# A change to a kernel

A Trainium2 kernel in Tile. Each change is traced through the code before it is run; then its result is given, and at the end why.

## The inputs

From the reference program:

~~~python
D_MODEL = 1024
BATCH = 1
SEQ = 256
DEPTH = 2
HEAD_DIM = 64
FOX_HEADS = 8
FOX_WIDTH = FOX_HEADS * HEAD_DIM
DIFF_HEADS = 4
DIFF_QK_WIDTH = DIFF_HEADS * 2 * HEAD_DIM
DIFF_V_DIM = 2 * HEAD_DIM
DIFF_V_WIDTH = DIFF_HEADS * DIFF_V_DIM
IN_SPLIT_SIZES = (FOX_WIDTH, FOX_WIDTH, FOX_WIDTH, FOX_HEADS, DIFF_QK_WIDTH, DIFF_QK_WIDTH, DIFF_V_WIDTH, D_MODEL, D_MODEL)
IN_SPLIT_POINTS = tuple(int(p) for p in np.cumsum(IN_SPLIT_SIZES)[:-1])
N_IN = int(sum(IN_SPLIT_SIZES))
FOX_V_OFFSET = 2 * FOX_WIDTH
DIFF_V_OFFSET = 3 * FOX_WIDTH + FOX_HEADS + 2 * DIFF_QK_WIDTH
BLOCK_Q = 128
REL_BUCKETS = 32
REL_MAX_DISTANCE = 128
FGATE_BIAS_INIT = 3.0
D_FF = 2816
N_EXPERTS = 8
TOP_K = 2
D_FF_EXPERT = 3584
LN_EPS = 1e-5
SUBLN_EPS = 1e-5
DEEPNORM_ALPHA = (2.0 * DEPTH) ** 0.25
DEEPNORM_BETA = (8.0 * DEPTH) ** -0.25
N_DENSE = (DEPTH + 1) // 2
N_MOE = DEPTH // 2
kernel_name = 'hybrid_fox_diffattn_deepnorm_moe'
~~~

The reference program's inputs, by name, type and shape:

~~~text
x: float32 [1, 256, 1024]
ln_in_g: float32 [1024]
ln_in_b: float32 [1024]
w_in: float32 [2, 1024, 5128]
b_fgate: float32 [2, 8]
lam_q1: float32 [2, 64]
lam_k1: float32 [2, 64]
lam_q2: float32 [2, 64]
lam_k2: float32 [2, 64]
subln_g: float32 [2, 128]
w_branch_fox: float32 [2, 512, 1024]
w_branch_diff: float32 [2, 512, 1024]
w_out: float32 [2, 1024, 1024]
ln_mix_g: float32 [2, 1024]
ln_mix_b: float32 [2, 1024]
rel_bias: float32 [32, 4]
w_ffn_gate_up: float32 [1, 1024, 5632]
w_ffn_down: float32 [1, 2816, 1024]
w_router: float32 [1, 1024, 8]
w_expert_gate_up: float32 [1, 8, 1024, 7168]
w_expert_down: float32 [1, 8, 3584, 1024]
ln_ffn_g: float32 [2, 1024]
ln_ffn_b: float32 [2, 1024]
~~~

## The kernel

This version passes the check below. Parts that the changes do not touch are left out, as marked.

~~~python
import math
from contextlib import ExitStack
import numpy as np
import concourse.bass as bass
from concourse import mybir
F32 = mybir.dt.float32
F32R = mybir.dt.float32r
BF = mybir.dt.bfloat16
I32 = mybir.dt.int32
AF = mybir.ActivationFunctionType
OP = mybir.AluOpType
AX = mybir.AxisListType.X
D = 1024
# ... lines 14 to 22 left out
EPS = 1e-5
BIG = -1e30
C_FQ, C_FK, C_FV, C_FG = 0, 512, 1024, 1536
C_DQ, C_DK, C_DV, C_GA, C_GB = 1544, 2056, 2568, 3080, 4104
# ... lines 27 to 58 left out
        self.raw, self.size, self.part = raw, size, {"h": [], "l": []}
# ... lines 60 to 64 left out
class Packed:
    half = [slice(0, 64), slice(64, 128)]
    def __init__(self, body, name, place, slots, room, gates, acc, banks, rides=False):
        self.b, self.nc, self.rides = body, body.nc, rides
        self.name, self.place, self.slots, self.room = name, place, slots, room
        self.gates, self.acc = gates, acc
        self.bank, self.out_bank = banks
        self.parts = 128 // slots
# ... lines 73 to 98 left out
    def up_end(self, p, bks, cuts):
        pool, _, _, gtag, gbufs = self.room
# ... lines 101 to 110 left out
        tag, bufs = self.room[1:3]
# ... lines 112 to 136 left out
        nc, half, (pool, _, _, gtag, gbufs) = self.nc, self.half, self.room
# ... lines 138 to 177 left out
    def last(self, keys, ws, st):
        nc, b, half = self.nc, self.b, self.half
# ... lines 180 to 191 left out
        def give(h, t, y):
            cs = slice(h * 512, h * 512 + 512)
# ... lines 194 to 204 left out
    def end(self):
        nc, half = self.nc, self.half
        y = [self.b.row_tile("y", F32R) for _ in range(2)]
        self.b.split(*y, self.dn)
        def f():
            back = [[self.b.got[self.name][1][half[h], t * 128:(t + 1) * 128] for t in range(2)] for h in range(2)]
            for t in range(2):
                bks = [self.out_bank() for _ in half]
                self.b.in_turn([(bk, back[h][t], y[i][half[h]], i == 0, i == 1) for i in range(2) for h, bk in enumerate(bks)])
                for h, bk in enumerate(bks):
                    cs = slice(h * 512, h * 512 + 512)
                    nc.vector.scalar_tensor_tensor(self.acc[t][:, cs], bk, self.gates[t][:, self.place:self.place + 1], self.acc[t][:, cs],
                                                   op0=OP.mult, op1=OP.add)
        self.b.later_on(f)
class Body:
    def __init__(self, ctx, tc, a):
        self.tc, self.nc, self.a = tc, tc.nc, a
        self.const = ctx.enter_context(tc.tile_pool(name="const", bufs=1))
        self.keep = ctx.enter_context(tc.tile_pool(name="keep", bufs=2))
# ... lines 224 to 226 left out
    def side(self, ctx, name):
        return ctx.enter_context(self.tc.tile_pool(name=name, bufs=1, side="right", reuse_waits="tile"))
# ... lines 229 to 241 left out
    def keep_busy(self, n, bank, behind=None):
        with ExitStack() as ctx:
            if behind:
                ctx.enter_context(self.tc.issue_after(behind.ins))
            for _ in range(n):
                self.mm(bank, self.onesb, self.onesb[:, None, :].to_broadcast([128, 4, 128]), True, True)
# ... lines 248 to 251 left out
    def hrow(self, name, dt=F32):
        return self.keep.tile([128, D], dt, name=name, tag="h", bufs=4)
    def weights_in(self, ctx, name, slots, size, parts, part):
        self.wp = self.pp = ctx.enter_context(self.tc.tile_pool(name=name, bufs=1, reuse_waits="tile"))
        self.raws, self.parts = (slots, size), (parts, parts, part)
    def raw(self):
        n, size = self.raws
        return self.wp.tile([128, size], F32, name="raw", tag="raw", bufs=n)
    def load(self, src):
# ... lines 261 to 263 left out
        for i in range(0, n, size):
            raw = self.raw()[:, :size]
            self.loaded = self.nc.sync.dma_start(raw.rearrange("p (a b) -> p a b", b=B), src[:, i // B:(i + size) // B])
            for x, y in zip(self.whole_of, ([raw[:, j:j + B] for j in range(0, size, B)], [self.loaded])):
                x += y
            m = min(size, n // 2)
            out += [(raw[:, j:j + m], slice(i + j, i + j + m)) for j in range(0, size, m)]
        return out
    def piece(self, src, behind=None):
        A, B = src.shape[1], src.shape[2]
        raws = self.load(src)
        each = A * B // 2
        out, made = [], []
        for i in range(A * B // each):
            made.append([self.pp.tile([128, self.parts[2]], F32R, name=p, tag=p, bufs=n) for p, n in zip(("whi", "wlo"), self.parts)])
            out += [[x[:, k * B:(k + 1) * B] for x in made[i]] for k in range(each // B)]
        with ExitStack() as ctx:
            for x in behind or ():
                ctx.enter_context(self.tc.issue_after(x.ins))
            for raw, cs in raws:
                at = slice(cs.start % each, (cs.stop - 1) % each + 1)
                self.parted = self.split(*(x[:, at] for x in made[cs.start // each]), raw)
        return out
# ... lines 287 to 290 left out
            raw = pool.tile([128, PW], F32, name="raw", tag=tag, bufs=bufs)
            self.loaded = self.nc.sync.dma_start(raw[:, :512 * m], w[:, k, 512 * c:512 * (c + m)])
            self.ready[p, k] = Slot(raw, 512 * m, self.loaded)
    def slot(self, src, split=False):
        m, n = src.shape[1:]
        raw = self.raw()
        self.loaded = self.nc.sync.dma_start(raw[:, :m * n].rearrange("p (a b) -> p a b", b=n), src)
        w = Slot(raw, m * n, self.loaded)
        if split:
            for a in range(0, w.size, 1024):
                n = min(1024, w.size - a)
                both = [pool.tile([128, 1024], F32R, name="w" + p, tag="w" + p, bufs=4) for p, pool in (("hi", self.pp), ("lo", self.wp))]
                for p, x in zip("hl", both):
                    w.part[p].append(x)
                self.parted = self.split(both[0][:, :n], both[1][:, :n], raw[:, a:a + n])
        return w
    def tok(self, out, xT, k0, w, t, c0, c1, first, last):
        xh, xl = xT[:2]
        for i, (wh, wl) in enumerate(w):
            h = xh(k0 + i, t)
            self.mm(out, h, wh[:, c0:c1], first and i == 0, False)
            self.mm(out, h, wl[:, c0:c1], False, False)
            self.mm(out, xl(k0 + i, t), wh[:, c0:c1], False, last and i == len(w) - 1)
    def feat(self, out, xT, k0, w, c0):
        xh, xl = xT
        for i, (wh, wl) in enumerate(w):
            h = xh(k0 + i, None)
            self.mm(out, wl[:, c0:c0 + 128], h, i == 0, False)
            self.mm(out, wh[:, c0:c0 + 128], h, False, False)
            self.mm(out, wh[:, c0:c0 + 128], xl(k0 + i, None), False, i == len(w) - 1)
    def feat_wide(self, out, xT, k0, w, c0):
        both = xT[2]
        for i, (wh, wl) in enumerate(w):
            steps = [(out, wh, both(k0 + i)), (out[:, :256], wl, both(k0 + i)[:, :256])]
            for j, (o, part, x) in enumerate(steps if i == 0 else steps[::-1]):
                self.mm(o, part[:, c0:c0 + 128], x, i + j == 0, j == 1 and i == len(w) - 1)
    def summed(self, out, bank, scale=1.0):
        x = self.wk.tile([128, 512], F32, name="sums", tag="sums", bufs=2)
        self.nc.scalar.activation(x, bank, AF.Copy, scale=scale)
# ... lines 330 to 333 left out
    def wide(self, name, gran):
        t = {}
        for part in "hl":
            for half in range(2):
                t[part, half] = gran(name + part + str(half), F32R)
        def get(part):
            def f(kt, tt):
                g = t[part, kt // 4]
                c = (kt % 4) * 256
                if tt is None:
                    return g[:, c:c + 256]
                return g[:, c + tt * 128:c + tt * 128 + 128]
            return f
        return t, (get("h"), get("l"))
    def stream(self, name):
        both = [self.wk.tile([128, 4, 2, 256], F32R, name=f"{name}{half}", tag="hT", bufs=2) for half in range(2)]
        t = {(p, half): both[half][:, :, i] for half in range(2) for i, p in enumerate("hl")}
        def get(part):
            def f(kt, tt):
                g = t[part, kt // 4][:, kt % 4]
                return g if tt is None else g[:, tt * 128:tt * 128 + 128]
            return f
        return t, (get("h"), get("l"), lambda kt: both[kt // 4][:, kt % 4].rearrange("p i s -> p (i s)"))
    def put_T(self, parts, src, tt):
# ... lines 358 to 360 left out
        cut = [(p if len(p.shape) == 3 else p.rearrange("p (k s) -> p k s", s=256))[:, :, tt * 128:(tt + 1) * 128] for p in parts]
        return self.split(cut[0], cut[1], b.rearrange("p (k s) -> p k s", s=128))
    def put_T_first(self, parts, src, tt):
        b = self.tp_bank()
        for i in range(4):
            self.nc.tensor.transpose(b[:, i * 128:(i + 1) * 128], src[:, i * 128:(i + 1) * 128], self.ident)
        cut = [(p if len(p.shape) == 3 else p.rearrange("p (k s) -> p k s", s=256))[:, :, tt * 128:(tt + 1) * 128] for p in parts]
        b3 = b.rearrange("p (k s) -> p k s", s=128)
        first = self.nc.scalar.activation(cut[0], b3, AF.Copy)
        return lambda: (first, self.nc.vector.tensor_sub(cut[1], b3, cut[0].bitcast(F32)))
    def rsqrt(self, v, n):
        nc = self.nc
        y, q, m = (self.keep.tile([128, 4], F32, name=f"rs_{i}", bufs=4)[:, :n] for i in "yqm")
        nc.vector.tensor_scalar(y.bitcast(I32), v.bitcast(I32), -0.5, float(0x5F3759DF), op0=OP.mult, op1=OP.add)
        nc.vector.tensor_scalar(m, v, -0.5, None, op0=OP.mult)
        for _ in range(3):
            if n == 1:
                nc.vector.scalar_tensor_tensor(q, y, m, y, op0=OP.mult, op1=OP.mult)
# ... lines 379 to 381 left out
            nc.vector.scalar_tensor_tensor(y, q, 1.5, y, op0=OP.add, op1=OP.mult)
        return y
    def gb_load(self, g, b, tag):
        nc = self.nc
        out = []
        for ap in (g, b):
            halves = []
            for hf in range(2):
                x = tag[0].tile([128, 512], F32, name="ln_gb", tag=tag[1], bufs=tag[2])
                nc.sync.dma_start(x, bass.AP(tensor=ap.tensor, offset=ap.offset + hf * 512, ap=[[0, 128], [1, 512]]))
                halves.append(x)
            out.append(halves)
        return out
    def ln_tile(self):
        return self.keep.tile([128, 2, 6], F32, name="ln_st", bufs=4)
    def ln_stats(self, r, st, hf):
        self.nc.vector.bn_stats(out=st[:, hf], in_=r[:, hf * 512:(hf + 1) * 512])
    def ln_pair(self, st):
        nc = self.nc
        mv = self.keep.tile([128, 2, 2], F32, name="ln_mv2")
        for t in range(2):
            nc.vector.bn_aggr(out=mv[:, t], in_=st[t])
        ve = self.keep.tile([128, 2], F32, name="ln_ve2")
# ... lines 405 to 410 stand in the diff
        nc.vector.bn_aggr(out=mv, in_=st)
# ... lines 412 to 417 stand in the diff
        for hf in range(2):
            cs = slice(hf * 512, hf * 512 + 512)
            nc.vector.scalar_tensor_tensor(r[:, cs], r[:, cs], mv[:, 0:1], gb[0][hf], op0=OP.subtract, op1=OP.mult)
            self.applied = nc.vector.scalar_tensor_tensor(r[:, cs], r[:, cs], rstd, gb[1][hf], op0=OP.mult, op1=OP.add)
            last = then(hf)
        return last
    def setup(self):
        nc, a, c = self.nc, self.a, self.const
        pool = nc.gpsimd
        self.onesb = self.wk.tile([128, 128], BF, name="onesb", bufs=1)
        pool.memset(self.onesb, 1.0)
        self.one = self.wk.tile([128, 512], F32, name="one", tag="p2", bufs=2)[0:1, 0:128]
        pool.memset(self.one, 1.0)
        idle = self.o_bank()
        self.keep_busy(4, idle)
        gb = self.spread()
        self.keep_busy(3, idle, self.made)
        def pattern(name, shape, dt, base_val, cmp, fill, base, step, mult, tag=None, home=None):
# ... lines 436 to 438 left out
                x = (home or c).tile(shape, dt, name=name, **({"bufs": 1} if home else {}))
            pool.memset(x, base_val)
            pool.affine_select(out=x, in_=x, compare_op=cmp, fill=fill, base=base,
                               pattern=[[step, shape[1]]], channel_multiplier=mult)
# ... lines 443 to 464 left out
        for t in range(2):
            x = self.at.tile([128, 128], F32, name=f"lx{t}", bufs=1)
            pool.memset(x, 0.0)
            self.lx.append(x)
# ... lines 469 to 472 left out
        for n in ("ln_mix_g", "ln_mix_b"):
            x = c.tile([128, 8], F32, name="r" + n)
            pool.dma_start(x, a[n][DEPTH - 1].rearrange("(k p) -> p k", p=128))
            self.wgb.append(x)
        self.rows = c.tile([128, 30], F32, name="rows")
        nc.gpsimd.dma_start(self.rows, a["c_rows"])
        return gb
    def spread(self):
        nc = self.nc
        gb = []
        for i in range(4):
            bk = self.mm_bank() if i < 3 else self.aux_bank()
            self.mm(bk, self.one, self.gb_rows[i % 2][0:1, (i // 2) * 512:(i // 2) * 512 + 512], True, True)
            x = self.wk.tile([128, 512], F32, name="ln_gb", tag="gb", bufs=4)
            self.gb_last = nc.scalar.activation(x, bk, AF.Copy)
            gb.append(x)
        return [[gb[0], gb[2]], [gb[1], gb[3]]]
# ... lines 490 to 510 left out
    def mixer_small(self, l):
# ... lines 512 to 517 left out
        bf = bc(a["b_fgate"][l], 8, "bf")
        lam4 = [bc(a[n][l], 64, n) for n in ("lam_q1", "lam_k1", "lam_q2", "lam_k2")]
        sub = bc(a["subln_g"][l], 128, "sub")
        s2 = self.at.tile([128, 2], F32, name="lam_s", bufs=1)
        for i in range(2):
            nc.vector.tensor_mul(lam4[2 * i], lam4[2 * i], lam4[2 * i + 1])
            nc.vector.tensor_reduce(s2[:, i:i + 1], lam4[2 * i], axis=AX, op=OP.add)
        nc.scalar.activation(s2, s2, AF.Exp)
        neg = self.at.tile([128, 1], F32, name="lam_n", bufs=1)
        nc.vector.scalar_tensor_tensor(neg, s2[:, 1:2], -lam_init, s2[:, 0:1], op0=OP.add, op1=OP.subtract)
        nc.vector.tensor_scalar(sub, sub, 1.0 - lam_init, None, op0=OP.mult)
        return bf, neg, sub
    def forget(self, x):
# ... lines 531 to 534 left out
        nc.vector.scalar_tensor_tensor(e, x, -1.0, x, op0=OP.mult, op1=OP.min)
        nc.scalar.activation(e, e, AF.Exp)
        nc.vector.tensor_scalar(u, e, 1.0, None, op0=OP.add)
        nc.scalar.activation(ln, u, AF.Ln)
        nc.vector.tensor_scalar(w, u, -1.0, None, op0=OP.add)
# ... lines 540 to 543 left out
        nc.vector.scalar_tensor_tensor(x, x, 0.0, ln, op0=OP.min, op1=OP.subtract)
# ... lines 545 to 557 left out
        nc.vector.tensor_scalar(R, chf, r[:, 0:1], r[:, 2:3], op0=OP.mult, op1=OP.add)
        nc.vector.scalar_tensor_tensor(L, cl, r[:, 1:2], R, op0=OP.mult, op1=OP.add)
        nc.vector.tensor_scalar(R, chf, r[:, 3:4], r[:, 5:6], op0=OP.mult, op1=OP.add)
        nc.vector.scalar_tensor_tensor(R, cl, r[:, 4:5], R, op0=OP.mult, op1=OP.add)
        RA = []
        for b in range(2):
            x = self.hrow("cum_RA", F32R).rearrange("p (h k) -> p h k", k=256)
            nc.vector.tensor_tensor(x, R[:, None, :].to_broadcast([128, 4, 256]),
                                    r[:, 6 + 4 * b:10 + 4 * b, None].to_broadcast([128, 4, 256]), op=OP.mult)
            RA.append(x)
# ... lines 568 to 579 left out
    def blocks_T(self, p):
        b = self.tp_bank()
        for i in range(4):
            self.nc.tensor.transpose(b[:, i * 128:(i + 1) * 128], p[:, i * 128:(i + 1) * 128], self.ident)
        pT = self.at.tile([128, 512], F32, name="pT", tag="pT", bufs=2)
        self.nc.scalar.activation(pT, b, AF.Copy)
        return pT
    def mixer(self, l, xT):
        nc, a, tc = self.nc, self.a, self.tc
        w = a["w_in"][l].rearrange("(k p) n -> p k n", p=128)
        with tc.issue_after(self.late[1].ins):
            bf, lamn, sub = self.mixer_small(l)
# ... lines 592 to 598 stand in the diff
                        vps[t, hf] = self.aux_bank() if hf else self.mm_bank()
                    self.tok(vps[t, hf][:, :260], xT, k0, wpc, t, hf * 260, hf * 260 + 260, i == 0, i == 3)
        if l == 0:
            with tc.issue_after(self.made.ins):
                self.setup_bias()
        fg = self.at.tile([128, 2, 8], F32, name="fg", bufs=1)
        for t in range(2):
            v["f", t] = self.at.tile([128, 512], F32, name="fv", tag="v", bufs=4)
            nc.vector.tensor_add(fg[:, t], vps[t, 1][:, 252:260], bf)
            nc.scalar.activation(v["f", t][:, 0:260], vps[t, 0][:, :260], AF.Copy)
            nc.scalar.activation(v["f", t][:, 260:512], vps[t, 1][:, :252], AF.Copy)
        qk = {}
        def proj(nm, c0, scale):
            qk[nm] = self.gran(nm)
            for i in range(2):
                wpc = self.piece(w[:, :, c0 + 256 * i:c0 + 256 * i + 256])
                for j in range(2):
                    b = self.mm_bank()
                    self.feat_wide(b, xT, 0, wpc, j * 128)
                    self.summed(qk[nm][:, (2 * i + j) * 256:(2 * i + j + 1) * 256], b, scale)
                yield
            qk[nm] = qk[nm].rearrange("p (j s) -> p j s", s=256)
        def values():
            dps = {}
            for i in range(2):
                wpc = self.piece(w[:, 4 * i:4 * i + 4, C_DV:C_DV + 512])
                for t in range(2):
                    if i == 0:
                        dps[t] = self.mm_bank()
                    self.tok(dps[t], xT, 4 * i, wpc, t, 0, 512, i == 0, i == 1)
                yield
# ... lines 630 to 632 left out
        def beside(main, side, skip):
            for n, _ in enumerate(main):
                if n >= skip:
                    next(side, None)
            for _ in side:
                pass
        for part in (proj("fq", C_FQ, 0.125), proj("fk", C_FK, 1.0)):
            for _ in part:
                pass
# ... lines 642 to 645 left out
        def y_T(half):
            if half not in yts:
                yts[half] = [self.gran("yT", F32R) for _ in range(2)]
            return yts[half]
        def fox():
            for t in range(2):
# ... lines 652 to 654 left out
                for g in range(t + 1):
                    p3 = []
                    for b in range(2):
                        ps = self.aux_bank()
                        p3.append(ps.rearrange("p (n w) -> p n w", w=kw))
# ... lines 660 to 662 left out
                    rows = [slice(b * 64, b * 64 + 64) for b in range(2)]
# ... lines 664 to 666 left out
                    for b in range(2):
# ... lines 668 to 670 left out
                        for i in range(n):
                            cs = slice(i * kw, (i + 1) * kw)
                            nc.vector.tensor_scalar(p[:, cs], p[:, cs], r[:, i:i + 1], None, op0=OP.mult)
                        ps.append(p)
                    yield
# ... lines 676 to 680 left out
                    yield
                cut = [p.rearrange("p (k s) -> p k s", s=256)[:, :, t * 128:(t + 1) * 128] for p in y_T(0)]
                self.split(*cut, o.rearrange("p (k s) -> p k s", s=128))
        def diff():
            for t in range(2):
                o = self.o_bank()
                kw = 128 * (t + 1)
                for g, n in ([(0, 4)] if t == 0 else [(0, 2), (2, 2)]):
                    pp = []
                    p3 = []
                    for c in range(2):
                        p3.append(self.aux_bank().rearrange("p (n w) -> p n w", w=kw))
# ... lines 693 to 696 left out
                    for c in range(2):
# ... lines 698 to 700 left out
                        if c == 1:
                            nc.vector.tensor_scalar(r[:, :n], r[:, :n], lamn, None, op0=OP.mult)
                        pp.append((p, r))
                    (p1, r1), (p2, r2) = pp
                    for i in range(n):
                        cs = slice(i * kw, (i + 1) * kw)
                        nc.vector.tensor_scalar(p1[:, cs], p1[:, cs], r1[:, i:i + 1], None, op0=OP.mult)
                        nc.vector.scalar_tensor_tensor(p1[:, cs], p2[:, cs], r2[:, i:i + 1], p1[:, cs],
                                                       op0=OP.mult, op1=OP.add)
# ... lines 710 to 716 left out
                    yield
# ... lines 718 to 720 left out
                nc.vector.tensor_reduce(ss, yd.rearrange("p (h e) -> p h e", e=128), axis=AX, op=OP.add)
                nc.vector.tensor_scalar(ss, ss, 1.0 / 128.0, EPS, op0=OP.mult, op1=OP.add)
                rs = self.rsqrt(ss, 4)
                yd3 = yd.rearrange("p (h e) -> p h e", e=128)
                nc.vector.tensor_tensor(yd3, o.rearrange("p (h e) -> p h e", e=128),
                                        rs[:, :, None].to_broadcast([128, 4, 128]), op=OP.mult)
                nc.vector.tensor_tensor(yd3, yd3, sub[:, None, :].to_broadcast([128, 4, 128]), op=OP.mult)
                self.put_T(y_T(1), yd, t)
        gate = {}
        for nm, c0 in (("a", C_GA), ("b", C_GB)):
            for half in range(2):
                gate[nm, half] = self.gran(f"gate{nm}")
        def gating(i):
            for nm, c0 in (("a", C_GA), ("b", C_GB)):
                wpc = self.piece(w[:, :, c0 + 256 * i:c0 + 256 * i + 256])
                x = gate[nm, i // 2][:, (i % 2) * 512:(i % 2) * 512 + 512]
                for j in range(2):
                    b = self.mm_bank()
                    self.feat_wide(b, xT, 0, wpc, j * 128)
                    self.summed(x[:, j * 256:(j + 1) * 256], b)
                nc.scalar.activation(x, x, AF.Tanh, scale=0.5)
                yield
        beside(fox(), (z for part in (proj("dk", C_DK, 1.0), proj("dq", C_DQ, 0.125), values()) for z in part), 0)
        beside(diff(), (z for i in range(4) for z in gating(i)), 0)
        yT = [lambda kt, _, p=p: yts[kt // 4][p][:, (kt % 4) * 256:(kt % 4) * 256 + 256] for p in range(2)]
        mt, mT = self.stream("mT")[:2] if l == DEPTH - 1 else self.wide("mT", self.gran)
        wb = [a[n][l].rearrange("(k p) n -> p k n", p=128) for n in ("w_branch_fox", "w_branch_diff")]
        for i in range(2):
            wpc = [self.piece(wb[j][:, :, 512 * i:512 * i + 512]) for j in range(2)]
            for jp in range(2):
                parts = []
                for br in range(2):
                    b = self.mm_bank()
                    for j in range(2):
                        self.feat(b[:, j * 256:(j + 1) * 256], yT, 4 * br, wpc[br], (2 * jp + j) * 128)
                    m = self.wk.tile([128, 512], F32, name="mrg", tag=("p", "p2")[br], bufs=2)
                    nc.vector.scalar_tensor_tensor(m, gate["ab"[br], i][:, jp * 512:jp * 512 + 512], 1.0, b,
                                                   op0=OP.add, op1=OP.mult)
                    parts.append(m)
                m = parts[0]
                nc.vector.tensor_add(m, m, parts[1])
# ... lines 762 to 764 left out
                nc.scalar.activation(hi, m3, AF.Copy, scale=0.5)
                nc.vector.scalar_tensor_tensor(lo, m3, 0.5, hi.bitcast(F32), op0=OP.mult, op1=OP.subtract)
# ... lines 767 to 772 left out
    def router(self):
# ... lines 774 to 777 left out
        for i, x in enumerate(self.wgb):
            nc.vector.tensor_tensor(both[:, :, i], w3, x[:, :, None].to_broadcast([128, 8, 8]), op=OP.mult)
# ... lines 780 to 786 left out
        nc.vector.tensor_scalar(self.wsum[:, 0:8], b[:, 0:8], -1.0, None, op0=OP.mult)
        nc.vector.tensor_copy(self.wsum[:, 8:16], b[:, 8:16])
    def out_norm(self, h, xT, w, nk, g, b, routed=False):
        gb = self.gb_load(g, b, (self.wk, "gb", 4))
        first = nk % 4
        cuts = ([(0, first)] if first else []) + [(k, 4) for k in range(first, nk, 4)]
        ps, pcs = {}, {}
        r = [self.hrow("h") for _ in range(2)]
        st = [self.ln_tile() for _ in range(2)]
        out = []
        def load(i, hf):
            k0, n = cuts[i]
            pcs[i, hf] = self.piece(w[:, k0:k0 + n, hf * 512:hf * 512 + 512])
        def go(i, hf, t, part=None):
            k0, n = cuts[i]
# ... lines 802 to 804 left out
            last = k0 + z == nk
            self.tok(ps[t, hf], xT, k0 + a, pcs[i, hf][a:z], t, 0, 512, i + a == 0, last)
            if last:
                cs = slice(hf * 512, hf * 512 + 512)
                with self.tc.high_priority():
                    self.nc.vector.scalar_tensor_tensor(r[t][:, cs], h[t][:, cs], ALPHA, ps[t, hf], op0=OP.mult, op1=OP.add)
                    self.ln_stats(r[t], st[t], hf)
        def norm(t):
            if t == 0:
                out.extend(self.stream("hT"))
            return self.ln_apply(r[t], self.ln_scale(st[t]), gb,
                                 lambda hf: self.put_T([out[0][p, hf] for p in "hl"], r[t][:, hf * 512:(hf + 1) * 512], t))
# ... lines 817 to 822 left out
        lgb = self.o_bank() if routed else None
        turned = {}
        def turn(t, hf):
            if not routed:
# ... lines 827 to 832 left out
        def choose(t, hf):
            if not routed:
# ... lines 835 to 838 left out
        behind = {1: [(turn, 0, 0)], 2: [(choose, 0, 0)], 6: [(turn, 0, 1)], 7: [(choose, 0, 1), (turn, 1, 0)],
                  8: [(choose, 1, 0)], 9: [(turn, 1, 1), (choose, 1, 1)]}
        spare = self.mm_bank() if routed else self.o_bank()
        with self.tc.manual_schedule(engines={mybir.EngineType.PE}):
            for i in range(3):
                load(*p[i])
                go(*p[i], 0, 0)
                go(*p[i], 0, 1)
            load(*p[3])
            for n, (i, part, t) in enumerate(((0, 0, 1), (0, 1, 1), (1, 0, 1), (3, 0, 0), (3, 1, 0), (1, 1, 1), (2, 0, 1), (2, 1, 1), (3, 0, 1), (3, 1, 1))):
                go(*p[i], t, part)
                for f, *x in behind.get(n, ()):
# ... lines 851 to 857 stand in the diff
            for t in range(2):
                mv, rstd = self.ln_scale(st[t])
                scales.append((mv, rstd))
                x = self.rt.tile([128, 8], F32, name="lgx", bufs=2)
                self.nc.vector.scalar_tensor_tensor(x, self.wsum[:, 0:8], mv[:, 0:1], lgb[:, 8 * t:8 * t + 8], op0=OP.mult, op1=OP.add)
                self.nc.vector.scalar_tensor_tensor(lg[:, t], x, rstd, self.wsum[:, 8:16], op0=OP.mult, op1=OP.add)
                if t == 0:
                    self.ln_apply(r[t], scales[t], gb, lambda hf: None)
            routing = self.route(lg)
            hot = next(routing)
            with self.tc.issue_after(self.hot_last.ins):
                self.ln_apply(r[1], scales[1], gb, lambda hf: None)
            return r, (hot, routing)
        with self.tc.high_priority():
            self.hold = norm(0)
        self.first, self.late = None, self.hold
        norm(1)
        return r, out[1]
    def ffn(self, xT):
# ... lines 877 to 879 left out
        for i in range(11):
# ... lines 881 to 883 left out
            elif i % 2 == 0:
                for part in "hl":
                    hg[part, i // 2] = self.gran("hf" + part, F32R)
            if i == 0:
                pcs = [self.piece(w[:, :, c0:c0 + 256], self.hold if c0 else None) for c0 in (0, D_FF)]
                for t in range(2):
# ... lines 890 to 898 left out
                    cut = [hg[p, 0].rearrange("p (k s) -> p k s", s=256)[:, 0:2, t * 128:(t + 1) * 128] for p in "hl"]
# ... lines 900 to 902 left out
            for c0, x in ((256 * i, s), (D_FF + 256 * i, u)):
                wpc = self.piece(w[:, :, c0:c0 + 256])
                for j in range(2):
                    bk = self.mm_bank() if x is s else self.aux_bank()
                    self.feat_wide(bk, xT, 0, wpc, j * 128)
# ... lines 908 to 911 left out
            cs = slice((i % 2) * 512, (i % 2) * 512 + 512)
            self.split(hg["h", i // 2][:, cs], hg["l", i // 2][:, cs], s)
# ... lines 914 to 919 left out
    def route(self, lg):
# ... lines 921 to 934 left out
        V.tensor_tensor(eq, eq, self.tri8[:, None].to_broadcast([128, 2, 8, 8]), op=OP.mult)
        V.tensor_add(gt, gt, eq)
        rank = small("rank", [128, 2, 8])
        V.tensor_reduce(rank, gt, axis=AX, op=OP.add)
# ... lines 939 to 944 left out
        V.scalar_tensor_tensor(key, cb[:, 0:8], 8.0, self.rows[:, 14:22], op0=OP.mult, op1=OP.add)
# ... lines 946 to 949 left out
        V.tensor_reduce(place, cmp, axis=AX, op=OP.add)
# ... lines 951 to 953 left out
        def by_place(name, src):
            x = small("bp_t", [128, 8, 8])
            V.tensor_tensor(x, at, src[:, None, :].to_broadcast([128, 8, 8]), op=OP.mult)
            y = small(name, [128, 8])
            V.tensor_reduce(y, x, axis=AX, op=OP.add)
            return y
        eid = by_place("eid", self.iota[:, 0:8])
        eidi = small("eidi", [128, 8], I32)
# ... lines 962 to 966 left out
        V.scalar_tensor_tensor(posm, pb[:, 0:16], 1.0, sel, op0=OP.add, op1=OP.mult)
        V.tensor_scalar(posm, posm, -1.0, None, op0=OP.add)
        V.tensor_copy(cnt, cb[:, 0:8])
        self.keep_busy(14, self.mm_bank(), self.made)
        both = small("pos_t", [128, 2, 8, 8])
        V.tensor_tensor(both, at[:, None].to_broadcast([128, 2, 8, 8]),
                        posm.rearrange("p (t e) -> p t e", e=8)[:, :, None, :].to_broadcast([128, 2, 8, 8]), op=OP.mult)
        pos = small("pos", [128, 2, 8])
        V.tensor_reduce(pos, both, axis=AX, op=OP.add)
# ... lines 976 to 978 left out
        yield hot
        yield eidi
# ... lines 981 to 987 left out
        V.tensor_reduce(s, comb, axis=AX, op=OP.add)
        V.reciprocal(s, s)
        V.tensor_tensor(comb, comb, s[:, :, None].to_broadcast([128, 2, 8]), op=OP.mult)
# ... lines 991 to 994 left out
        overi = small("overi", [128, 8], I32)
# ... lines 996 to 998 left out
        mxi = small("omaxi", [128, 1], I32)
        V.tensor_copy(mxi, mx)
        yield gates, overi, mxi
    def one_hots(self, hot, wants):
        for t in range(2):
            at = 0
            for _, place, first, w in wants:
                x = self.nc.vector.tensor_scalar(hot[:, t, at:at + w], self.iota[:, first:first + w], self.pos[t][:, place:place + 1],
# ... lines 1007 to 1009 left out
    def gather(self, h, wants, bank, hot=None):
# ... lines 1011 to 1017 left out
        xs, cols, at = [], [], 0
        for name, place, first, w in wants:
            cols.append(slice(at, at + w))
            at += w
            if w == 128:
                xs.append([self.hgran("x" + p, F32R).rearrange("p (k s) -> p k s", s=128) for p in "hl"])
            else:
                xs.append(self.wk.tile([128, 8, w], F32, name="xs", tag=f"xs{name}", bufs=1))
        each = min(512 // W, 4)
        groups = [[k0, min(each, KT - k0), None] for k0 in range(0, KT, each)]
        for go in [groups] if whole else [[x] for x in groups]:
            for t in range(2):
                for x in go:
                    k0, n, bk = x
                    if t == 0:
                        x[2] = bk = bank()
                    for i in range(n):
                        self.mm(bk[:, i * W:(i + 1) * W], h[t][:, (k0 + i) * 128:(k0 + i + 1) * 128], hot[:, t],
                                t + i == 0, t == 1 and i == n - 1)
            for k0, n, bk in go:
                self.gathered(xs, wants, cols, bk, k0, n, W)
        for x, (name, place, first, w), cs in zip(xs, wants, cols):
            tb = self.tp_bank()
            rows = [hot[:, t, cs] for t in range(2)]
            if w < 128:
                many = self.row_tile("many")
                for t in range(2):
                    rows[t] = many[:, t * 128:(t + 1) * 128]
                    nc.vector.tensor_copy(rows[t].rearrange("p (a s) -> p a s", s=w),
                                          hot[:, t, None, cs].to_broadcast([128, 128 // w, w]))
# ... lines 1048 to 1059 left out
        for x, (_, _, _, w), cs in zip(xs, wants, cols):
# ... lines 1061 to 1084 left out
    def in_turn(self, products, after=()):
# ... lines 1086 to 1110 left out
    def job(self, wg, wd, name, side, gates, place, acc, banks):
# ... lines 1112 to 1126 left out
        def x(k):
            return [g(k) for g in self.got[name][0]]
# ... lines 1129 to 1156 left out
        def down(i, j):
            first, last = i + j == 0, i == 6 and j == 2
# ... lines 1159 to 1168 left out
        def end():
            ys = []
# ... lines 1171 to 1174 left out
            def f():
                for hf, y in enumerate(ys):
                    cs = slice(hf * 512, hf * 512 + 512)
# ... lines 1178 to 1231 left out
    def moe(self, ctx, h, routing, g, b):
        first, routing = routing
# ... lines 1234 to 1236 left out
        def weights(e):
            sg = wg[bass.ds(e, 1)].rearrange("o (k p) n -> p (o k) n", p=128)
            sd = wd[bass.ds(e, 1)]
            def down(keys, c0=0, n=D):
                (r, s, j), (r1, _, j1) = keys[0], keys[-1]
                if r1 == r:
                    return sd[:, r:r + 128 * s].rearrange("o (p s) n -> p (o s) n", s=s)[:, j:j1 + 1, c0:c0 + n]
                return sd[:, r:r1 + 128 * s].rearrange("o (g p s) n -> p (o g) s n", p=128, s=s)[:, :, j, c0:c0 + n]
            return lambda k0, nk, c0, n: sg[:, k0:k0 + nk, c0:c0 + n], down
        self.banks(ctx, "experts_ps", mm=4, tp=2, aux=2)
        pool = self.pk = self.wk
        self.ahead(self.wp, "raw", RING, self.tiles[:2 * KT - AHEAD] + self.tiles[2 * KT:RING + AHEAD])
# ... lines 1249 to 1257 left out
        def chain(places, banks):
            for k, place in enumerate(places):
# ... lines 1260 to 1265 left out
                if place < 3:
# ... lines 1267 to 1269 left out
                    up, down = self.job(*weights(eid[place]), name, side, gates, place, acc, banks)
                else:
                    tile = Packed(self, name, place, SLOTS[place], (pool, "near", 4, "gsilu", 3), gates, acc, banks)
                    up, down = self.plain_job(*weights(eid[place]), tile, place == places[-1], self.ready if place == 7 else ())
                yield from up
                for n, z in enumerate(down):
                    if n == 4 and k + 1 < len(places) and places[k + 1] in groups:
                        self.gather(h, groups[places[k + 1]], self.tp_bank)
                    yield z
        def merge(x, y, parts, lead):
            i = j = 0
            ends = [(sum(p[0] for p in parts[:n + 1]), sum(p[1] for p in parts[:n + 1])) for n in range(len(parts))]
            at = (0, 0)
            for n, (ex, ey) in enumerate(ends):
                ly = ey - (lead if n == len(ends) - 1 else 0)
                while i < ex or j < ey:
                    if i < ex and (i - at[0]) * (ly - at[1]) <= (j - at[1]) * (ex - at[0]):
                        i += 1
                        yield next(x)
                    else:
                        j += 1
                        yield next(y)
# ... lines 1292 to 1294 left out
        self.gather(h, self.wanted[:1], self.mm_bank, first[:, :, :32])
        def both_chains():
            for i in range(KT):
                if i == 4:
                    self.gather(h, self.wanted[1:], self.mm_bank, first[:, :, 32:])
                yield next(small)
            self.front.close()
            self.pp = self.side(self.later, "parts")
            yield from merge(big, small, MERGE, 4)
        for n, z in enumerate(both_chains()):
# ... lines 1305 to 1307 left out
            if n == 70:
# ... lines 1309 to 1313 left out
                def branch():
                    while self.put_off:
                        self.flush()
                    self.overflow(h, gates, overi, most, weights, eid, acc)
                self.branch = branch
                self.last_st = [self.ln_tile() for _ in range(2)]
            if n == 72:
                order.close()
            if n == 160:
                gb = self.spread_rows(g, b)
            if n == 14:
                with tc.issue_after(self.parted[0].ins):
                    for t in range(2):
                        acc.append(self.hrow(f"acc{t}"))
                        nc.scalar.activation(acc[t], h[t], AF.Copy, scale=ALPHA)
        scales = self.ln_pair(self.last_st)
        for t in range(2):
            def store(hf):
                cs = slice(hf * 512, hf * 512 + 512)
                nc.sync.dma_start(a["out"][t * 128:(t + 1) * 128, cs], acc[t][:, cs])
            self.ln_apply(acc[t], scales[t], gb, store)
    def spread_rows(self, g, b):
# ... lines 1336 to 1338 left out
        gb = [[self.pp.tile([128, 512], F32, name="ln_gb", tag="far", bufs=4) for _ in range(2)] for _ in range(2)]
        for row, xs in zip((g, b), gb):
            for hf, x in enumerate(xs):
                nc.sync.dma_start(x[0:1], row[None, hf * 512:(hf + 1) * 512])
        def f():
            for x in gb[0] + gb[1]:
# ... lines 1345 to 1348 left out
        return gb
    def overflow(self, h, gates, overi, most, weights, eid, acc):
        nc, tc = self.nc, self.tc
        with tc.If(most > 0):
            for place, base in enumerate(SLOTS):
                more = nc.values_load(overi[0:1, place:place + 1], min_val=-S, max_val=S)
                for n in range(2 if place == 7 else 1):
                    with tc.If(more > 128 * n):
                        self.rest(h, self.pos, gates, weights(eid[place]), place, base + 128 * n, acc)
    def rest(self, h, pos, gates, w, place, base, acc):
# ... lines 1359 to 1363 left out
        for t in range(2):
            nc.vector.tensor_scalar(col[:, t:t + 1], pos[t][:, place:place + 1], -float(base), None, op0=OP.add)
# ... lines 1366 to 1368 left out
            hot.append(x)
# ... lines 1370 to 1381 left out
        for c in range(7):
            bks = []
            for c0 in (512 * c, FE + 512 * c):
# ... lines 1385 to 1389 left out
                bks.append(bk)
# ... lines 1391 to 1399 left out
            hT.append(x)
        for hf in range(2):
# ... lines 1402 to 1406 left out
            cs = slice(hf * 512, hf * 512 + 512)
            y = self.row_tile("o_y")
            nc.scalar.activation(y, dn, AF.Copy)
            for t in range(2):
                bk = self.mm_bank()
                self.mm(bk, back[:, t * 128:(t + 1) * 128], y, True, True)
                nc.vector.scalar_tensor_tensor(acc[t][:, cs], bk, gates[t][:, place:place + 1], acc[t][:, cs],
                                               op0=OP.mult, op1=OP.add)
    def run(self):
        with ExitStack() as early, ExitStack() as later, ExitStack() as front:
            with ExitStack() as ctx:
                self.ng = 11
                self.weights_in(ctx, "dense_w", 5, PW, 6, PW // 2)
                self.wk = ctx.enter_context(self.tc.tile_pool(name="dense", bufs=2))
# ... lines 1421 to 1425 left out
            with ExitStack() as ctx:
                self.neh = 7
                self.weights_in(ctx, "experts_w", RING, PW, 0, 0)
                self.wk = ctx.enter_context(self.tc.tile_pool(name="experts", bufs=2, reuse_waits="tile"))
                self.moe(ctx, h, routing, self.a["ln_ffn_g"][1], self.a["ln_ffn_b"][1])
    def dense(self):
        nc, a = self.nc, self.a
        x = a["x"][0]
        self.gb_rows = []
        for n in ("ln_in_g", "ln_in_b"):
            self.gb_rows.append(self.gran("gbr"))
            nc.scalar.dma_start(self.gb_rows[-1][0:1], a[n][None, :])
        xs = []
        for t in range(2):
            r = self.hrow("h")
            nc.sync.dma_start(r, x[t * 128:(t + 1) * 128, :])
            xs.append(r)
# ... lines 1443 to 1462 stand in the diff
            mT, wo = self.mixer(l, hT)
            if l == DEPTH - 1:
                self.tiles = [(p, k) for p in range(len(WIDE)) for k in range(KT)]
                self.ready = {}
                self.ahead(self.side(self.front, "ahead"), "ahead", AHEAD, self.tiles[2 * KT - AHEAD:2 * KT])
            h, hT = self.out_norm(h, mT, wo, KT, a["ln_mix_g"][l], a["ln_mix_b"][l], l == DEPTH - 1)
            if l == 0:
                fT = self.ffn(hT)
                wd = a["w_ffn_down"][0].rearrange("(k p) n -> p k n", p=128)
                h, hT = self.out_norm(h, fT, wd, FK, a["ln_ffn_g"][l], a["ln_ffn_b"][l])
        return h, hT
_INS = ["x", "ln_in_g", "ln_in_b", "w_in", "b_fgate", "lam_q1", "lam_k1", "lam_q2", "lam_k2", "subln_g",
# ... lines 1475 to 1493 left out
~~~

## The check

Each version is built for the chip and then run in the instruction-level simulator with its race detector on. The run must end, and the outputs must be finite and agree with the reference within bounds. A version can fail by a data race, a semaphore race, a deadlock, NaN or inf, wrong values, a read of memory that it has not written, or a refusal by the build. The simulator fills memory that was never written with NaN and refuses most reads of bytes that still belong to an earlier tile. Tile gives a tile its slot at its first write; tiles of one tag take their slots in the order in which the code first writes them, while other ready work may be reordered; a deadlock over slots is found when the kernel is built. The race detector takes semaphore waits and drains, with what follows from them, as order. Queue order serves between TensorE's matmuls and transposes, except in the row-tile case below; on another engine it does not order a compute instruction's write after an earlier compute instruction's read, whatever the distance. It also counts as data races, when nothing orders them, two engines on one PSUM bank and 32-partition quadrant, reads included; two matmuls from different row tiles of one tiling mode into one bank and quadrant; and two Pool instructions in which different Q7 cores both read or both write the same 16 partitions, the cores being counted from each operand's start partition. A wait on an engine's compute instruction covers its earlier compute instructions. Most reads of SBUF or PSUM bytes last written under another tensor's name are refused, padding included.

## Change 1, to the kernel above

~~~diff
--- before.py
+++ after.py
@@ -405,6 +405,32 @@
         nc.vector.tensor_scalar(ve, mv[:, :, 1], EPS, None, op0=OP.add)
         rs = self.rsqrt(ve, 2)
         return [(mv[:, t], rs[:, t:t + 1]) for t in range(2)]
+    def ln_both(self, st):
+        nc = self.nc
+        out = []
+        for t in range(2):
+            mv = self.keep.tile([128, 2], F32, name="ln_mv")
+            nc.vector.bn_aggr(out=mv, in_=st[t])
+            out.append(mv)
+        ves = [self.keep.tile([128, 1], F32, name="ln_ve") for _ in range(2)]
+        for mv, ve in zip(out, ves):
+            nc.vector.tensor_scalar(ve, mv[:, 1:2], EPS, None, op0=OP.add)
+        chains = [self.rsqrt_steps(ve) for ve in ves]
+        for ys in zip(*chains):
+            pass
+        return list(zip(out, ys))
+    def rsqrt_steps(self, v):
+        nc = self.nc
+        y, q, m = (self.keep.tile([128, 4], F32, name=f"rs_{i}", bufs=4)[:, :1] for i in "yqm")
+        nc.vector.tensor_scalar(y.bitcast(I32), v.bitcast(I32), -0.5, float(0x5F3759DF), op0=OP.mult, op1=OP.add)
+        yield y
+        nc.vector.tensor_scalar(m, v, -0.5, None, op0=OP.mult)
+        yield y
+        for _ in range(3):
+            nc.vector.scalar_tensor_tensor(q, y, m, y, op0=OP.mult, op1=OP.mult)
+            yield y
+            nc.vector.scalar_tensor_tensor(y, q, 1.5, y, op0=OP.add, op1=OP.mult)
+            yield y
     def ln_scale(self, st):
         nc = self.nc
         mv = self.keep.tile([128, 2], F32, name="ln_mv")
@@ -412,6 +438,10 @@
         ve = self.keep.tile([128, 1], F32, name="ln_ve")
         nc.vector.tensor_scalar(ve, mv[:, 1:2], EPS, None, op0=OP.add)
         return mv, self.rsqrt(ve, 1)
+    def ln_half(self, r, scale, g, b):
+        mv, rstd = scale
+        self.nc.vector.scalar_tensor_tensor(r, r, mv[:, 0:1], g, op0=OP.subtract, op1=OP.mult)
+        self.applied = self.nc.vector.scalar_tensor_tensor(r, r, rstd, b, op0=OP.mult, op1=OP.add)
     def ln_apply(self, r, scale, gb, then):
         nc = self.nc
         mv, rstd = scale
@@ -592,7 +622,7 @@
         vps = {}
         v = {}
         for i, k0 in enumerate((0, 2, 4, 6)):
-            wpc = self.piece(w[:, k0:k0 + 2, C_FV:C_FV + 520], self.hold if i else self.first)
+            wpc = self.pieces[i] if l == 0 else self.piece(w[:, k0:k0 + 2, C_FV:C_FV + 520], self.hold if i else self.first)
             for t in range(2):
                 for hf in range(2):
                     if i == 0:
@@ -851,7 +881,7 @@
                     if routed and n == 9:
                         self.keep_busy(3, spare)
                     f(*x)
-            self.keep_busy(11 if routed else 3, spare)
+            self.keep_busy(11 if routed else 9, spare)
         if routed:
             scales = []
             lg = self.rt.tile([128, 2, 8], F32, name="lg")
@@ -1443,20 +1473,32 @@
         gb = self.setup()
         tt, hT = self.stream("hT")
         st = [self.ln_tile() for _ in range(2)]
+        w = a["w_in"][0].rearrange("(k p) n -> p k n", p=128)
+        self.pieces = []
+        def weights():
+            k0 = 2 * len(self.pieces)
+            self.pieces.append(self.piece(w[:, k0:k0 + 2, C_FV:C_FV + 520]))
+        def half(t, scale, hf):
+            cs = slice(hf * 512, hf * 512 + 512)
+            self.ln_half(xs[t][:, cs], scale, gb[0][hf], gb[1][hf])
+            return self.put_T_first([tt[p, hf] for p in "hl"], xs[t][:, cs], t)
         with self.tc.manual_schedule(engines={mybir.EngineType.DVE}):
-            for hf in range(2):
-                self.ln_stats(xs[0], st[0], hf)
             for t in range(2):
-                scale = self.ln_scale(st[t])
-                splits = []
-                self.ln_apply(xs[t], scale, gb, lambda hf: splits.append(self.put_T_first([tt[p, hf] for p in "hl"], xs[t][:, hf * 512:(hf + 1) * 512], t)))
-                first = [self.applied, self.gb_last]
                 for hf in range(2):
-                    last = splits[hf]()
-                    if t == 0:
-                        self.ln_stats(xs[1], st[1], hf)
-                if t == 0:
-                    self.hold, self.first = last, first
+                    self.ln_stats(xs[t], st[t], hf)
+            scale = self.ln_both(st)
+            parts = [half(0, scale[0], hf) for hf in range(2)]
+            weights()
+            parts[0]()
+            weights()
+            parts[1]()
+            weights()
+            parts = [half(1, scale[1], 0)]
+            weights()
+            parts.append(half(1, scale[1], 1))
+            for x in parts:
+                last = x()
+        self.hold = last
         h = xs
         self.late = last
         for l in range(DEPTH):
~~~

### Trace

1. The hunks, in order.
 - `ln_both`, `rsqrt_steps`: tiles `ln_mv`, `ln_ve` (pool `keep`, bufs 2) and `rs_y`, `rs_q`, `rs_m` (bufs 4), VectorE only.
 - `ln_half`: two `scalar_tensor_tensor` on a 512-column half; sets `self.applied`.
 - `mixer`: for `l == 0`, takes `self.pieces[i]` instead of calling `self.piece(...)`. Tags `raw`, `whi`, `wlo`.
 - `out_norm`: `keep_busy` 3 becomes 9 in the unrouted case, bank `spare`.
 - `dense`: four `weights()` calls inside the DVE `manual_schedule` block, among statistics, normalisation and `put_T_first`. Tiles `tt`, `xs`, `raw`, `whi`, `wlo`, transpose banks. `self.first` is no longer set; `self.hold` is now the last split of t = 1.

2. `ln_both`. `mv` for t = 0 and t = 1 occupy both `ln_mv` slots, and both `ln_ve` tiles occupy their two. Each chain takes one tile of `rs_y`, `rs_q`, `rs_m`, so two of four slots. Can the interleaving lose the result? Each generator yields 1 + 1 + 3*2 = 8 times, always `y`. `zip(*chains)` makes eight trips and then stops, with `ys` = (y0, y1), both finished: the last instruction precedes the eighth yield. The steps match `rsqrt` for n = 1 as far as it is printed: initial guess, -0.5·v, then q = y·m·y and y = (q+1.5)·y. `list(zip(out, ys))` gives (mv, rstd) pairs, which `ln_half` unpacks. The next `ln_mv` tile comes in a later `ln_scale`, after both readers are traced. This closes.

3. `ln_half`. `r` is `xs[t][:, cs]`, `g` and `b` are `gb[0][hf]` and `gb[1][hf]`, all [128, 512] and all starting at partition 0. The operations are those of `ln_apply`. `put_T_first` gets the same slice as before. `parts[0]()` and `parts[1]()` run closures whose `cut` and `b3` are locals of their own call, so no late binding occurs. Each t opens two transposes before a closure runs, as many as the removed block opened per t. The bank rotation is in left-out lines, but the number outstanding per t is unchanged.

4. `self.first`. The expression in `mixer` evaluates `self.piece(..., self.hold if i else self.first)` only when `l` is 1. By then `out_norm` has run `self.first, self.late = None, self.hold`, and `behind or ()` accepts None. No missing attribute on that path.

5. `weights()`: how many slots does it need? `piece` receives `src` with A = 2, B = 520, so `each = A * B // 2` = 520 and `range(A * B // each)` has two trips. Every trip makes one `whi` and one `wlo`. `weights_in(ctx, "dense_w", 5, PW, 6, PW // 2)` sets `self.parts = (6, 6, PW // 2)`, so both tags have bufs = 6. In order:
 - piece 0: whi 1, 2 and wlo 1, 2
 - piece 1: 3, 4
 - piece 2: 5, 6
 - piece 3: 7, 8
 Six slots are full after piece 2. whi 7 needs one of these to come free, such as the slot of whi 1. The staging tiles need about one `raw` per piece, four against 5 slots, since a 1040-element row fits a tile whose half already holds 1024-element parts. So `raw` is not the bound.

6. Who releases whi 1? Its readers are the tok matmuls of piece 0, now traced in `mixer` after the whole block. The slot rule is by release after all accessors, and matmuls may be scheduled early if their operands are ready. So the question is: can every reader of whi 1 run before piece 3 is written?
 In `tok` with t = 1, k0 = 0, i = 0 the matmuls are `self.mm(out, h, wh...)`, `self.mm(out, h, wl...)` and `self.mm(out, xl(k0 + i, t), wh...)`. The third reads `xl(0, 1)`: the low part of `tt`, half 0, columns 128 to 255 of kt 0. It also reads whi 1. So whi 1 is free only after `xl(0, 1)` exists.

7. Who writes `xl(0, 1)`? It is the `self.nc.vector.tensor_sub(cut[1], b3, cut[0].bitcast(F32))` inside the closure returned by `half(1, scale[1], 0)`. That closure runs in `for x in parts: last = x()`, after the fourth `weights()` in the code. For t = 0 the closures run before weights 2 and 3, so t = 0 is no obstacle.

8. Does the DVE have to pass piece 3 first? The block is `manual_schedule(engines={mybir.EngineType.DVE})`, so DVE instructions keep the written order. Written order from the third call on:
 - weights #3
 - `half(1, ·, 0)`: two stt on DVE
 - weights #4
 - `half(1, ·, 1)`: two stt
 - the two `tensor_sub` closures

 The body of `split` is left out. Its printed uses show its engines: `self.hold` was a pair (ScalarE activation, VectorE sub), handed as `behind` to hold back the splits of `piece` on both engines, and `self.late[1].ins` takes the second of such a pair from `put_T`. The split thus produces hi on ScalarE and lo = raw − hi on VectorE. Even if the hi part were on VectorE too, step 9 would stand.

9. The ring, for piece 3's first split:
 - VectorE lo subtraction of piece 3 reads whi 7, so it waits for the hi copy.
 - The hi copy is whi 7's first write, and needs a slot of tag `whi`.
 - whi 1 is released only after the t = 1 matmul of `xl(0, 1)` with whi 1.
 - That matmul needs the t = 1, half 0 `tensor_sub` on VectorE.
 - That `tensor_sub` stands behind piece 3's lo subtraction in the fixed VectorE order.

 Could another slot serve whi 7? whi 2 is read with `xl(1, 1)`; whi 3 and 4 (k = 2, 3) with `xl(2, 1)`, `xl(3, 1)`, all of half 0 and t = 1, written by the same `tensor_sub`. whi 5 and 6 (k = 4, 5) are read with half 1, t = 1, whose subtraction comes still later. No `whi` tile of the first three pieces can be freed. The suspicion follows through to the failure.

10. Could wlo alone have escaped? wlo 1 is read only with `xh(0, 0)` and `xh(0, 1)`, from ScalarE, so it might free early. wlo 2 is read at i = 1, behind the `xl(0, 1)` matmul accumulating into the same bank. It does not matter, as whi is already stuck.

11. Did the old code meet the same limit? There the pieces were made in `mixer`, each followed by its `tok` calls, and all subtractions for t = 0 and 1 were written earlier in the code. Piece 3 could wait for piece 0's matmuls, which needed nothing later. The new order removes that.

12. `keep_busy(9, spare)`. Six more bf16 matmuls into a bank obtained from `o_bank()`, each with start and stop flags, reading `onesb`. They are TensorE writes to one bank, ordered by the queue, and they add no reader. This closes.

13. Weighing. The statistics, the interleaved rsqrt, the half-wise normalisation and the extra warm-up matmuls hold. The prefetch needs eight tiles in each of two six-slot tags while their readers wait for VectorE work placed after the fourth piece. The cycle uses only fixed VectorE order, slot count and data dependences, so every schedule meets it. It concerns slots, so it should be reported when the kernel is built, as a deadlock.

Verdict before the run: it deadlocks (chance of passing: 4 in 100).

### Result

The version deadlocked.

~~~text
DeadlockException: Deadlock detected!
Tile bf_3930 (needed by I-3931, InstDMACopy from kernel.py::545) is waiting for a slot of tag 'bf' (without tag= or offset=, a tile's tag is its name) of pool 'att' (bufs=1); all of that tag's slots are held by bf_277.
Tile lam_q1_3932 (needed by I-3933, InstDMACopy from kernel.py::545) is waiting for a slot of tag 'lam_q1' (without tag= or offset=, a tile's tag is its name) of pool 'att' (bufs=1); all of that tag's slots are held by lam_q1_279.
Tile lam_k1_3934 (needed by I-3935, InstDMACopy from kernel.py::545) is waiting for a slot of tag 'lam_k1' (without tag= or offset=, a tile's tag is its name) of pool 'att' (bufs=1); all of that tag's slots are held by lam_k1_281.
Tile lam_q2_3936 (needed by I-3937, InstDMACopy from kernel.py::545) is waiting for a slot of tag 'lam_q2' (without tag= or offset=, a tile's tag is its name) of pool 'att' (bufs=1); all of that tag's slots are held by lam_q2_283.
Tile lam_k2_3938 (needed by I-3939, InstDMACopy from kernel.py::545) is waiting for a slot of tag 'lam_k2' (without tag= or offset=, a tile's tag is its name) of pool 'att' (bufs=1); all of that tag's slots are held by lam_k2_285.
Tile sub_3940 (needed by I-3941, InstDMACopy from kernel.py::545) is waiting for a slot of tag 'sub' (without tag= or offset=, a tile's tag is its name) of pool 'att' (bufs=1); all of that tag's slots are held by sub_287.
Tile whi_258 (needed by I-262, InstActivation from kernel.py::332) is waiting for a slot of tag 'whi' (without tag= or offset=, a tile's tag is its name) of pool 'dense_w' (bufs=6); all of that tag's slots are held by whi_218, whi_220, whi_229, whi_231, whi_240, whi_242.
Tile raw_709 (needed by I-710, InstDMACopy from kernel.py::266) is waiting for a slot of tag 'raw' (without tag= or offset=, a tile's tag is its name) of pool 'dense_w' (bufs=5); all of that tag's slots are held by raw_256, raw_426, raw_476, raw_527, raw_577.
[cut]
~~~

## Trying a fix

Step 9 found this: whi_258 is piece 3's first whi, and whi_218 to whi_242 are the six tiles of pieces 0 to 2. The fourth `weights()` set it off. It must follow both t = 1 closures; moving it keeps the prefetch and needs no extra slots.

~~~diff
--- before.py
+++ after.py
@@ -1494,9 +1494,8 @@
             parts[1]()
             weights()
-            parts = [half(1, scale[1], 0)]
-            weights()
-            parts.append(half(1, scale[1], 1))
+            parts = [half(1, scale[1], hf) for hf in range(2)]
             for x in parts:
                 last = x()
+        weights()
         self.hold = last
         h = xs
~~~

Three pieces fill six slots, and every VectorE step that piece 0's matmuls need now precedes the fourth split. That split stands outside the fixed order, so those matmuls can run and free whi and wlo. Four raw tiles fit five slots. The remaining risk is a second fault in left-out lines, such as bank rotation or a later wait that the first deadlock hid; the bf and raw lines look like consequences. Chance of passing: 85 in 100.

The patched version passed the check.

The run confirms that the deadlock is gone, for the check; the patched version was not run on a chip. The patch cures the fault. The fourth piece's split is no longer written ahead of the second half of t = 1; three pieces stay interleaved. "It must follow both t = 1 closures" is too strong: piece 0's matmuls read only k = 0 and 1, so by the slot count the half 0 closure is enough, though no run tried that order. "Four raw tiles fit five slots" rests partly on left-out lines of `load`.

## Why change 1 failed

A tile's slot comes free only after its last reader, and `manual_schedule` holds VectorE to written order. A split that waits for a slot must therefore not be written ahead of VectorE work which that slot's readers need. That all of the tag's slots were held shows in the message; the order comes from the code. Before the change each piece was made in `mixer`, after every subtraction of both t, so the same six slots were enough.

On a chip. The build stops while the instructions are being ordered, so no program exists and nothing reaches a chip.

The trace in hindsight. The verdict before the run was right, by the right cause, and steps 5 to 9 decided it. The message bears out the tag and its six holders. The waiting instruction is an activation, which supports step 8's reading that the hi part is made on ScalarE; that step rested on the left-out body of `split`.

Step 5's "about one `raw` per piece" rested on left-out lines of `load` and on the size of `PW`. Step 2's comparison and step 3's bank rotation also touched left-out lines. The patched version keeps those parts and passes, though no run tested them alone.

To carry over. When tiles are written inside a block whose engine order is fixed and their readers come later, count tiles per tag against bufs. For each tile over the count, check that whatever the readers of the tile whose slot it takes need from that engine is written before the work that waits for the slot.
